# A change to a kernel

A Trainium2 kernel in raw Bass. Each change is traced through the code before it is run; then its result is given, and at the end why.

## The inputs

From the reference program:

~~~python
D_MODEL = 1024
BATCH = 1
SEQ = 2048
DEPTH = 2
DEC_BATCH = 1
DEC_SEQ = 256
PAST_LEN = 128
N_MIXERS = 2
N_ATTN_LAYERS = (DEPTH + 1) // 2
N_FNET_LAYERS = DEPTH // 2
DA_HEADS = 8
DA_HEAD_DIM = D_MODEL // DA_HEADS // 2
DA_V_DIM = 2 * DA_HEAD_DIM
FN_GROUPS = 8
FN_GROUP_DIM = D_MODEL // FN_GROUPS
Q_BLOCK = 128
EPS = 1e-6
SUBLN_EPS = 1e-5
LAMBDA_STD = 0.1
kernel_name = "diffattn_fnet_interleaved_encoder"
_drawn_inputs = setup_inputs
def setup_inputs(seed: int = 0) -> dict:
    key = jax.random.key(seed)
    ks = jax.random.split(key, 16)
    D = D_MODEL
    na, nf = N_ATTN_LAYERS, N_FNET_LAYERS
    nrm = jax.random.normal
    return {
        "x_prompt": nrm(ks[0], (BATCH, SEQ, D), jnp.float32),
        "x_sample": nrm(ks[1], (DEC_BATCH, DEC_SEQ, D), jnp.float32),
        "attn_norm": 1.0 + 0.01 * nrm(ks[2], (na, D), jnp.float32),
        "attn_w_in": nrm(ks[3], (na, D, 4 * D), jnp.float32) * D ** -0.5,
        "attn_lambda_q1": LAMBDA_STD * nrm(ks[4], (na, DA_HEAD_DIM), jnp.float32),
        "attn_lambda_k1": LAMBDA_STD * nrm(ks[5], (na, DA_HEAD_DIM), jnp.float32),
        "attn_lambda_q2": LAMBDA_STD * nrm(ks[6], (na, DA_HEAD_DIM), jnp.float32),
        "attn_lambda_k2": LAMBDA_STD * nrm(ks[7], (na, DA_HEAD_DIM), jnp.float32),
        "attn_subln": 1.0 + 0.01 * nrm(ks[8], (na, DA_V_DIM), jnp.float32),
        "attn_w_out": nrm(ks[9], (na, D, D), jnp.float32) * D ** -0.5,
        "fnet_norm": 1.0 + 0.01 * nrm(ks[10], (nf, D), jnp.float32),
        "fnet_w_in": nrm(ks[11], (nf, D, 2 * D), jnp.float32) * D ** -0.5,
        "fnet_w_out": nrm(ks[12], (nf, D, D), jnp.float32) * D ** -0.5,
        "final_norm": 1.0 + 0.01 * nrm(ks[13], (D,), jnp.float32),
    }
def setup_inputs(seed=0):
    import zlib
    import numpy as np
    out = dict(_drawn_inputs(seed))
    spreads = {}
    factors = {'attn_norm': 5.878,
     'attn_lambda_k1': 3.78,
     'attn_lambda_q2': 3.988,
     'attn_subln': 8.0,
     'fnet_norm': 8.0,
     'final_norm': 5.483}
    for name, (base, spread) in spreads.items():
        noise = np.random.default_rng([zlib.crc32(name.encode()), seed]).standard_normal(out[name].shape)
        drawn = base * np.exp(spread * noise) if base else spread * noise
        out[name] = __import__('jax').numpy.asarray(drawn.astype(out[name].dtype))
    for name, factor in factors.items():
        out[name] = (out[name] * factor).astype(out[name].dtype)
    return out
~~~

## The kernel

This version passes the check below. Parts that the changes do not touch are left out, as marked.

~~~python
import math
from contextlib import ExitStack
import numpy as np
import concourse.bass as bass
from concourse import mybir
F32 = mybir.dt.float32
F32R = mybir.dt.float32r
ALU = mybir.AluOpType
ACT = mybir.ActivationFunctionType
AX_X = mybir.AxisListType.X
P = 128
D = 1024
KB = D // P
S_PROMPT, S_SAMPLE = 2048, 256
T = S_PROMPT + S_SAMPLE
HEADS = 8
HD = 64
GROUP = 512
# ... lines 19 to 26 left out
def wait(eng, sem, value):
    if not (isinstance(value, int) and value <= 0):
        eng.wait_ge(sem, value)
def hold(eng, held, sem, value):
    eng.wait_ge(sem, value)
    eng.sem_inc(held, 1)
def f32(ap):
    return ap.bitcast(F32)
# ... lines 35 to 40 left out
    def sb(self, name, shape, dt=F32):
        return self.stack.enter_context(self.nc.sbuf_tensor(f"{self.tag}_{name}", shape, dt))
    def ps(self, name, shape, dt=F32):
        return self.stack.enter_context(self.nc.psum_tensor(f"{self.tag}_{name}", shape, dt))
    def sem(self, name):
        self.sems.append(self.nc.alloc_semaphore(f"{self.tag}_{name}"))
        return self.sems[-1]
# ... lines 48 to 63 left out
def three_pass(pe, out, a_hi, a_lo, b_hi, b_lo, ks, first=True, last=True):
    mm = None
    for n, k in enumerate(ks):
        pe.matmul(out, a_hi(k), b_hi(k), start=first and n == 0, stop=False)
        pe.matmul(out, a_hi(k), b_lo(k), start=False, stop=False)
        mm = pe.matmul(out, a_lo(k), b_hi(k), start=False, stop=last and n == len(ks) - 1)
    return mm
# ... lines 71 to 108 left out
        stored = [m.sem(f"stored{s}") for s in range(2)]
# ... lines 110 to 143 left out
                def load(j, x):
                    for s in range(2):
                        t = 2 * j + s
                        if rows:
                            sp.wait_ge(transposed, t + 1)
                            sp.dma_start(xr[:, s], x(t)).then_inc(x_in[s], 16)
                        else:
                            sp.wait_ge(x_lo, t + 1)
                            sp.dma_start(x_tile(s), x(t)).then_inc(x_in[s], 16)
# ... lines 153 to 302 left out
def attend_prompt(nc, qk_hi, qk_lo, v_dram, o_dram, consts, lam_vectors):
    S, NB = S_PROMPT, S_PROMPT // P
    PAIR = 2 * P
    NP = NB // 2
    NC = NB // 4
    UNITS = 4 * NB + NC
    with ExitStack() as stack:
# ... lines 310 to 333 left out
        consts_in = m.sem("consts_in")
# ... lines 335 to 351 left out
        pool_held, sp_held = m.sem("pool_held"), m.sem("sp_held")
# ... lines 353 to 361 left out
        def unit(h, q, kind, c):
            n = place[(q, kind, c)]
            return UNITS * h + n - SKIPPED, n % 3, n
# ... lines 365 to 369 left out
        def run(eng, step, heads=HEADS, tail=5):
# ... lines 371 to 377 left out
        with nc.Block() as block:
# ... lines 379 to 406 left out
                def step(h, q, follows):
                    parts = step_parts(h, q)
                    i = NB * h + q
                    if parts["score"] and q % 2 == 0 and (q + 2 < NB or follows):
                        if not (isinstance(i, int) and i == 0):
                            hold(sp, sp_held, scores, 4 * i)
                        nxt = q // 2 + 1
                        load_q(h, nxt) if nxt < NP else load_q(h + 1, 0)
                    if parts["out"]:
                        g = NP * h + q // 2 - 3
                        hold(sp, sp_held, o_copied, g + 1)
                        s = (q // 2 - 3) % 2
                        prev, t0 = (h, (q // 2 - 3) * PAIR) if q >= 6 else (h - 1, (q // 2 - 3 + NP) * PAIR)
                        sp.dma_start(row(o_dram, prev, 0, P, t0, PAIR), o_out[:, s]).then_inc(o_stored[s], 16)
                    if follows and q == 4:
                        hold(sp, sp_held, turns, unit(h, 3, "v", NC - 1)[0] + 1)
                        load_v(h + 1)
                    if follows and q == NB - 1:
                        for n in range(2):
                            hold(sp, sp_held, scores, 4 * i + 2 * n + 2)
                            load_k(h + 1, n)
# ... lines 428 to 439 left out
            def _(pe):
                pe.wait_ge(consts_in, 64)
                def score_map(h, q, n):
# ... lines 443 to 448 left out
                    for c in range(NC):
# ... lines 450 to 457 left out
                        mm = pe.matmul(score[:, c], qb[:, s, n, at:at + P], kb[:, n, cols],
# ... lines 459 to 463 left out
                def turn_weights(h, q):
                    i = NB * h + q - 2
                    pe.wait_ge(weights, i + 1)
                    for c in range(NC):
                        u, b, n = unit(h, q, "w", c)
                        bank_free(u, n, h)
                        for x in range(4):
                            k = 4 * c + x
                            mm = pe.transpose(turned[:, b, x * P:(x + 1) * P],
                                              p0[:, (q - 2) % 4, k * P:(k + 1) * P], ident[:])
                        mm.then_inc(turns, 1)
                def turn_v(h, q, c):
# ... lines 476 to 478 left out
                    for x in range(4):
                        k = 4 * c + x
                        mm = pe.transpose(turned[:, b, x * P:(x + 1) * P], vt[:, k * P:(k + 1) * P], ident[:])
                    mm.then_inc(turns, 1)
                def pair_product(h, q, part):
# ... lines 484 to 486 left out
                    if c == 0:
                        last = unit(h, q - 1, "w", NC - 1) if q else None
# ... lines 489 to 493 left out
                    mm = three_pass(pe, o_acc[:], lambda k: vh[:, k], lambda k: vl[:, k],
# ... lines 495 to 498 left out
                def step(h, q):
                    parts = step_parts(h, q)
                    if parts["score"]:
                        score_map(h, q, 0)
                    if parts["weights"] and (parts["score"] or q < 2):
                        turn_weights(h, q)
                    if parts["score"]:
                        score_map(h, q, 1)
                    for part in range(2):
                        if parts["pairs"] and (parts["score"] or q < 4):
                            pair_product(h, q, part)
                        if parts["score"] and q in (2, 3):
                            turn_v(h, q, 2 * (q - 2) + part)
                run(pe, step)
            @block.scalar
            def _(act):
                lambda_exps(act, lam)
                def take_hi(h, q, kind, c):
                    u, b, _ = unit(h, q, kind, c)
                    act.wait_ge(turns, u + 1)
                    src = turned[:, b].rearrange("p (k t) -> p k t", k=4)
# ... lines 520 to 525 left out
                def exponentials(h, q, n):
# ... lines 527 to 536 left out
                    dst = p0[:, q % 4] if n == 0 else p1[:, q % 2]
# ... lines 538 to 542 left out
                def step(h, q):
                    parts = step_parts(h, q)
                    w = parts["weights"] and (parts["score"] or q < 2)
                    for c in range(3 if w else 0):
                        take_hi(h, q, "w", c)
                    if parts["score"]:
                        exponentials(h, q, 0)
                    if w:
                        take_hi(h, q, "w", 3)
                    if parts["out"]:
                        g = NP * h + q // 2 - 3
                        s = (q // 2 - 3) % 2
                        act.wait_ge(pair_done, g + 1)
                        wait(act, o_stored[s], 16 * (NP // 2 * h + (q // 2 - 3) // 2))
                        act.activation(o_out[:, s], o_acc[:], ACT.Copy).then_inc(o_copied, 1)
                    if parts["score"]:
                        exponentials(h, q, 1)
                        if q in (2, 3):
                            for part in range(2):
                                take_hi(h, q, "v", 2 * (q - 2) + part)
                run(act, step)
            @block.vector
            def _(dve):
# ... lines 566 to 583 left out
                def take_lo(h, q, kind, c):
                    u, b, _ = unit(h, q, kind, c)
                    dve.wait_ge(turned_hi, u + 1)
                    src = turned[:, b].rearrange("p (k t) -> p k t", k=4)
# ... lines 588 to 593 left out
                def step(h, q):
                    parts = step_parts(h, q)
                    i = NB * h + q
                    before = parts["before"] and (parts["score"] or q < 1)
                    if before:
                        inverse_sums(h, q, i - 1, (q - 1) % 2)
                    if parts["score"]:
                        maximum(h, q, 0)
                    if parts["weights"] and (parts["score"] or q < 2):
                        for c in range(NC):
                            take_lo(h, q, "w", c)
                    if parts["score"]:
                        maximum(h, q, 1)
                    if before:
                        dve.wait_ge(p1_scaled, i)
                        a = p0[:, (q - 1) % 4]
                        dve.scalar_tensor_tensor(out=a, in0=a, scalar=inv_sum[:, (q - 1) % 2, 0:1],
                                                 in1=p1[:, (q - 1) % 2], op0=ALU.mult,
                                                 op1=ALU.add).then_inc(weights, 1)
                    if parts["score"] and q in (2, 3):
                        for part in range(2):
                            take_lo(h, q, "v", 2 * (q - 2) + part)
                run(dve, step)
            @block.gpsimd
            def _(pool):
                pool.wait_ge(lam["done"], 2)
                def step(h, q):
                    parts = step_parts(h, q)
                    if not (parts["before"] and (parts["score"] or q < 1)):
                        return
                    b = p1[:, (q - 1) % 2]
                    hold(pool, pool_held, inverses, NB * h + q)
                    pool.tensor_scalar(b, b, inv_sum[:, (q - 1) % 2, 1:2], lam["neg"][:, 0:1],
                                       ALU.mult, ALU.mult).then_inc(p1_scaled, 1)
                run(pool, step)
def attend_sample(nc, qk_hi, qk_lo, v_dram, o_dram, consts, lam_vectors):
    S, NB, T0 = S_SAMPLE, S_SAMPLE // P, S_PROMPT
    with ExitStack() as stack:
# ... lines 632 to 655 left out
        consts_in = m.sem("consts_in")
# ... lines 657 to 674 left out
        with nc.Block() as block:
            @block.sync
            def _(sp):
# ... lines 678 to 706 left out
            def _(pe):
                pe.wait_ge(consts_in, 96)
                for h in range(HEADS + 1):
                    s = h % 2
                    if h < HEADS:
                        pe.wait_ge(head_in[s], 256 * (h // 2 + 1))
                        wait(pe, exps, 4 * (h - 1))
                        for n in range(2):
                            for q in range(NB):
# ... lines 716 to 719 left out
                                mm = pe.matmul(out, qb[:, s, n, at], kb[:, s, n], start=False, stop=True)
                        mm.then_inc(scores, 1)
                        wait(pe, v_lo, h)
                        for k in range(NB):
                            mm = pe.transpose(turned_v[:, k * P:(k + 1) * P], vt[:, s, k * P:(k + 1) * P], ident[:])
                        mm.then_inc(v_turned, 1)
                    if h >= 1:
# ... lines 727 to 729 left out
                        for k in range(NB):
                            for q in range(NB):
                                mm = pe.transpose(turned_w[:, (NB * k + q) * P:(NB * k + q + 1) * P],
# ... lines 733 to 740 left out
            def _(act):
# ... lines 742 to 764 left out
            def _(dve):
                lambda_dots(dve, lam)
                lambda_negative(dve, lam)
                for h in range(HEADS + 1):
# ... lines 769 to 778 left out
                    if h >= 1:
# ... lines 780 to 785 left out
                        dve.tensor_tensor(wtl[:, s].rearrange("p k t -> p (k t)"), turned_w[:],
                                          f32(wth[:, s].rearrange("p k t -> p (k t)")), ALU.subtract).then_inc(w_lo, 1)
# ... lines 788 to 792 left out
            def _(pool):
# ... lines 794 to 800 left out
WIDE = 384
def project_out(nc, tag, w_dram, branch, gate, residuals, ident_dram, out, subln=None, final_norm=None):
    NGR = T // WIDE
    TT = WIDE // P
    with ExitStack() as stack:
# ... lines 806 to 820 left out
        ah = m.sb("ah", [P, 2, KB, WIDE], F32R)
        al = m.sb("al", [P, 2, KB, WIDE], F32R)
# ... lines 823 to 826 left out
        consts_in = m.sem("consts_in")
# ... lines 828 to 843 left out
        stored = [m.sem(f"stored{s}") for s in range(2)]
# ... lines 845 to 875 left out
        def has(i):
            full = not isinstance(i, int)
            return (full or i < NGR, full or 1 <= i <= NGR, final_norm is not None and (full or i >= 2))
        def cols(src, k, g):
            return src[k, :, bass.ds(g * WIDE, WIDE)]
        with nc.Block() as block:
            @block.sync
            def _(sp):
                if subln is not None:
                    sp.dma_start(row_w[:], subln).then_inc(consts_in, 16)
                if final_norm is not None:
                    sp.dma_start(ident[:], ident_dram).then_inc(consts_in, 16)
                    sp.dma_start(fn[:], final_norm).then_inc(consts_in, 16)
# ... lines 889 to 892 left out
                def step(i, s):
                    prep, mult, finish = has(i)
                    for k in range(KB):
# ... lines 896 to 900 left out
                        if mult:
                            n = KB * (i - 1) + k
                            wait(sp, added, n - 1)
                            for r, src in enumerate(residuals):
                                sp.dma_start(res[:, k % 2, r], cols(src, k, i - 1)).then_inc(res_in[k % 2], 16)
                            if final_norm is None and not (isinstance(n, int) and n == 0):
                                sp.wait_ge(added, n)
                                kk, g = ((k - 1) % KB, i - 1 if k else i - 2)
                                sp.dma_start(cols(out, kk, g), x_out[:, kk % 2]).then_inc(stored[kk % 2], 16)
                        if finish and k % 2 == 0 and 0 < k <= 2 * TT:
                            tt = k // 2 - 1
                            sp.wait_ge(rows_done, 2 * (TT * (i - 2) + tt) + 4)
                            dst, at = finish_rows(i, tt)
                            sp.dma_start(dst[at, :], rows[:, (TT * s + tt) % 2]).then_inc(stored[(TT * s + tt) % 2], 16)
                    if final_norm is None and isinstance(i, int) and i == NGR:
                        sp.wait_ge(added, KB * NGR)
                        sp.dma_start(cols(out, KB - 1, NGR - 1), x_out[:, 1]).then_inc(stored[1], 16)
                def finish_rows(i, tt):
                    if isinstance(i, int):
                        tok = (i - 2) * WIDE + tt * P
                        return (out[0], slice(tok, tok + P)) if tok < S_PROMPT else \
                            (out[1], slice(tok - S_PROMPT, tok - S_PROMPT + P))
                    return out[0], bass.ds((i - 2) * WIDE + tt * P, P)
                run(sp, step)
                each = KB * NGR // 2 if final_norm is None else NT // 2
                for s in range(2):
                    sp.wait_ge(stored[s], 16 * each)
            @block.gpsimd
            def _(pool):
                held = m.sem("pool_held")
                def step(i, s):
                    if not has(i)[0]:
                        return
                    for k in range(KB):
                        n = KB * i + k
                        if subln is not None:
                            pool.wait_ge(normalised, n + 1)
                        else:
                            pool.wait_ge(unit_in[k % 2], 32 * (KB // 2 * i + k // 2 + 1))
                        wait(pool, a_hi, n - 1)
                        wait(pool, a_lo, n - 1)
                        pool.tensor_tensor(act_in[:, k % 2], normed[:, k % 2] if subln is not None else b_in[:, k % 2],
                                           g_in[:, k % 2], ALU.mult).then_inc(gated, 1)
                        pool.wait_ge(a_hi, n + 1)
                        pool.tensor_tensor(al[:, s, k], act_in[:, k % 2], f32(ah[:, s, k]),
                                           ALU.subtract).then_inc(a_lo, 1)
                run(pool, step)
            @block.tensor
            def _(pe):
                pe.wait_ge(consts_set, 3)
                if final_norm is not None:
                    pe.wait_ge(consts_in, 32)
                def token_sum(i, s):
                    pe.wait_ge(totals, KB * (i - 1))
                    wait(pe, token_roots, i - 2)
                    for tt in range(TT):
                        mm = pe.matmul(sums[:, 0, 2 * tt:2 * tt + 2], total[:, s, tt * P:(tt + 1) * P],
                                       ones[:, 0:2], start=True, stop=True)
                    mm.then_inc(token_sums, 1)
                def turn(i, s, n):
                    tt, half = divmod(n, 2)
# ... lines 962 to 965 left out
                    for x in range(4):
                        mm = pe.transpose(turned[:, n % 2, x * P:(x + 1) * P],
                                          x2g[:, s, 4 * half + x, tt * P:(tt + 1) * P], ident[:])
                    mm.then_inc(turns, 1)
                def step(i, s):
                    prep, mult, finish = has(i)
                    if finish:
                        token_sum(i, s)
                    for k in range(KB):
                        if mult:
                            n = KB * (i - 1) + k
                            if k == 0:
                                pe.wait_ge(a_lo, KB * i)
                            if isinstance(i, int) and i == 1:
                                pe.wait_ge(w_lo, KB)
                            wait(pe, added, n - 3)
                            o = 1 - s
                            three_pass(pe, acc[:, k % 4, :WIDE], lambda x: wh[:, x, k * P:(k + 1) * P],
                                       lambda x: wl[:, x, k * P:(k + 1) * P], lambda x: ah[:, o, x],
                                       lambda x: al[:, o, x], range(KB)).then_inc(products, 1)
                        if finish and k < 2 * TT:
                            turn(i, s, k)
                        if prep and subln is not None:
                            n = KB * i + k
                            pe.wait_ge(squared, n + 1)
                            wait(pe, rooted, n - 1)
                            pe.matmul(sums[:, k % 2, :WIDE], ones[:], sq[:, k % 2], start=True,
                                      stop=True).then_inc(summed, 1)
                run(pe, step)
            @block.scalar
            def _(act):
                act.wait_ge(consts_set, 3)
                for k in range(KB):
                    act.wait_ge(weights_in[k % 2], 16 * (k // 2 + 1))
                    act.activation(wh[:, k], raw[:, k % 2], ACT.Copy, scale=row_w[:, 0:1]).then_inc(w_hi, 1)
                if final_norm is not None:
                    act.wait_ge(consts_in, 32)
# ... lines 1003 to 1007 left out
                def step(i, s):
# ... lines 1009 to 1013 left out
                    for k in range(KB):
# ... lines 1015 to 1021 left out
                        if prep:
# ... lines 1023 to 1025 left out
                            act.activation(ah[:, s, k], act_in[:, k % 2], ACT.Copy).then_inc(a_hi, 1)
                        if mult and final_norm is not None:
# ... lines 1028 to 1031 left out
                            act.activation(x2g[:, o, k], x2[:, k % 2], ACT.Copy, scale=fn[:, k:k + 1]).then_inc(x2_scaled, 1)
# ... lines 1033 to 1036 left out
            def _(dve):
# ... lines 1038 to 1041 left out
                else:
                    dve.wait_ge(consts_in, 16)
# ... lines 1044 to 1046 left out
                if final_norm is not None:
                    dve.sem_inc(rows_done, 2)
                for k in range(KB):
# ... lines 1050 to 1054 left out
                    dve.tensor_tensor(wl[:, k], wg[:], f32(wh[:, k]), ALU.subtract).then_inc(w_lo, 1)
                def rows_out(i, s, n):
                    tt, half = divmod(n, 2)
# ... lines 1058 to 1060 left out
                    if half == 0:
                        before = 3 * ((i - 2) // 2) if isinstance(i, int) else (i - 2 - s) // 2 * 3
                        wait(dve, stored[slot], 16 * (before + (TT * s + tt) // 2))
                    dve.tensor_scalar(rows[:, slot, half * GROUP:(half + 1) * GROUP], turned[:, n % 2],
                                      rstd[:, s, tt:tt + 1], None, ALU.mult).then_inc(rows_done, 1)
                def step(i, s):
# ... lines 1067 to 1070 left out
                    for k in range(KB):
# ... lines 1072 to 1079 left out
                        if mult:
# ... lines 1081 to 1084 left out
                            src = acc[:, k % 4, :WIDE]
                            if final_norm is None:
                                dve.tensor_tensor(tmp[:, k % 2], src, res[:, k % 2, 0], ALU.add).then_inc(half_added, 1)
                                dve.wait_ge(half_added, n + 1)
                                wait(dve, stored[k % 2], 16 * (KB // 2 * (i - 1) + k // 2))
                                dve.tensor_tensor(x_out[:, k % 2], tmp[:, k % 2], res[:, k % 2, 1],
                                                  ALU.add).then_inc(added, 1)
                            else:
                                wait(dve, x2_squared, n - 1)
                                dve.tensor_tensor(x2[:, k % 2], src, res[:, k % 2, 0], ALU.add).then_inc(added, 1)
                                dve.wait_ge(x2_squared, n + 1)
                                if k == 0:
                                    wait(dve, token_sums, i - 2)
                                    dve.tensor_copy(total[:, o], x2sq[:, 0]).then_inc(totals, 1)
                                else:
                                    dve.wait_ge(totals, n)
                                    dve.tensor_tensor(total[:, o], total[:, o], x2sq[:, k % 2], ALU.add).then_inc(totals, 1)
                        if finish and k < 2 * TT:
                            if k == 0:
                                dve.wait_ge(token_inv, i - 1)
                            rows_out(i, s, k)
                run(dve, step)
def round12(a):
    def cut(x):
        m, e = np.frexp(x)
        return np.ldexp(np.rint(m * 4096) / 4096, e)
    hi = cut(a)
    return hi.astype(np.float32), cut(a - hi).astype(np.float32)
def fourier_constants():
    c = np.arange(P)
    turn = 2 * np.pi * np.outer(c, c) / P
    out = {}
    out["chan"] = np.stack(round12(np.concatenate([np.cos(turn), np.sin(turn)], 1)))
    S, H = S_PROMPT, S_PROMPT // 4
    norm = 1.0 / math.sqrt(S * P)
    t, k = np.arange(H)[:, None], np.arange(H)[None, :]
    alt = (-1.0) ** np.arange(H)
    odd_sin = np.sin(np.pi * (2 * k + 1) * t / (S // 2))
    odd_sin[0] = alt
    kinds = np.stack([np.cos(2 * np.pi * k * t / (S // 2)), np.cos(np.pi * (2 * k + 1) * t / (S // 2)),
                      np.sin(2 * np.pi * k * t / (S // 2)), odd_sin]) * norm
    out["time"] = np.stack(round12(kinds))
    extra = np.zeros((P, H))
    extra[0] = alt * norm
    out["extra"] = extra.astype(np.float32)
    nyq = np.zeros((5, P, 2))
    nyq[:4] = (alt * norm).reshape(4, P, 1)
    nyq[4, 0] = norm
    out["nyquist"] = np.ascontiguousarray(nyq.transpose(1, 0, 2)).astype(np.float32)
    S = S_SAMPLE
    t = np.arange(S)
    turn = 2 * np.pi * np.outer(t, t) / S
    out["short"] = np.stack(round12(np.stack([np.cos(turn), -np.sin(turn)]) / math.sqrt(S * P)))
    return {k: np.ascontiguousarray(v) for k, v in out.items()}
def fourier_prompt(nc, u_dram, f_dram, consts):
    S, H = S_PROMPT, S_PROMPT // 4
    TB = H // P
    NBK = 4 * TB + 1
    UN = (NBK + 3) // 4
    EXTRA = 4 * TB
    with ExitStack() as stack:
        m = Memory(nc, stack, "fp")
        th = m.sb("th", [P, 4, TB, H], F32R)
        tl = m.sb("tl", [P, 4, TB, H], F32R)
        extra = m.sb("extra", [P, H], F32R)
        nyq = m.sb("nyq", [P, TB + 1, 2], F32R)
        ch = m.sb("ch", [P, 2 * P], F32R)
        cl = m.sb("cl", [P, 2 * P], F32R)
        u = m.sb("u", [P, 2, S])
# ... lines 1154 to 1161 stand in the diff
        f = m.sb("f", [P, 2, S])
        chan = m.ps("chan", [P, 2, GROUP])
        time = m.ps("time", [P, 4, H])
        ny = m.ps("ny", [P, 2])
        sp_held = m.sem("sp_held")
        consts_in = m.sem("consts_in")
        zeroed = m.sem("zeroed")
        u_in = [m.sem(f"u_in{s}") for s in range(2)]
        ends = m.sem("ends")
        halves = m.sem("halves")
        mids = m.sem("mids")
        folds = m.sem("folds")
        f_hi = m.sem("f_hi")
        f_lo = m.sem("f_lo")
        chans = m.sem("chans")
        c_hi = m.sem("c_hi")
        c_lo = m.sem("c_lo")
        times = m.sem("times")
        x_copied = m.sem("x_copied")
        f_done = m.sem("f_done")
# ... lines 1182 to 1304 stand in the diff
                        near, far = even[:, 0:quarter], even[:, half:quarter:-1]
                        dve.tensor_tensor(blocks(0), near, far, ALU.add).then_inc(folds, 1)
                        dve.tensor_tensor(blocks(1), near, far, ALU.subtract).then_inc(folds, 1)
                        near, far = odd[:, 1:quarter], odd[:, half - 1:quarter:-1]
                        dve.tensor_tensor(blocks(2)[:, 1:], near, far, ALU.subtract).then_inc(folds, 1)
                        dve.tensor_tensor(blocks(3)[:, 1:], near, far, ALU.add).then_inc(folds, 1)
                        dve.tensor_copy(fold[:, EXTRA, 0:1], even[:, quarter:quarter + 1]).then_inc(mids, 1)
# ... lines 1312 to 1338 stand in the diff
    with ExitStack() as stack:
        m = Memory(nc, stack, "fs")
        th = m.sb("th", [P, 2, TB, S], F32R)
        tl = m.sb("tl", [P, 2, TB, S], F32R)
        ch = m.sb("ch", [P, 2 * P], F32R)
        cl = m.sb("cl", [P, 2 * P], F32R)
        u = m.sb("u", [P, HEADS, S])
        uh = m.sb("uh", [P, HEADS, S], F32R)
        ul = m.sb("ul", [P, HEADS, S], F32R)
        ah = m.sb("ah", [P, 2, TB, 2 * P], F32R)
        al = m.sb("al", [P, 2, TB, 2 * P], F32R)
        f = m.sb("f", [P, HEADS, S])
        chan = m.ps("chan", [P, 2, TB * 2 * P])
        out = m.ps("out", [P, 2, GROUP])
        consts_in, u_in, u_hi, u_lo = (m.sem(x) for x in ("consts_in", "u_in", "u_hi", "u_lo"))
        chans, c_hi, c_lo = (m.sem(x) for x in ("chans", "c_hi", "c_lo"))
        sums, copied, stored = (m.sem(x) for x in ("sums", "copied", "stored"))
        with nc.Block() as block:
            @block.sync
            def _(sp):
                sp.dma_start(u[:], u_dram[:, :, T0:T].rearrange("a p t -> p a t")).then_inc(u_in, 16)
                for dst, src in ((ch, consts["chan"][0]), (cl, consts["chan"][1])):
                    sp.dma_start(f32(dst[:]), src).then_inc(consts_in, 16)
                for kind in range(2):
                    for dst, part in ((th, 0), (tl, 1)):
                        sp.dma_start(f32(dst[:, kind]),
                                     consts["short"][part, kind].rearrange("(b p) k -> p b k", p=P)).then_inc(consts_in, 16)
                sp.wait_ge(copied, HEADS)
                sp.dma_start(f_dram[:, :, T0:T].rearrange("a p t -> p a t"), f[:]).then_inc(stored, 16)
                sp.wait_ge(stored, 16)
            @block.tensor
            def _(pe):
                pe.wait_ge(consts_in, 16 * 6)
                pe.wait_ge(u_lo, 1)
                for i in range(HEADS + 1):
                    s = i % 2
                    if i < HEADS:
                        wait(pe, c_lo, i - 1)
                        for b in range(TB):
                            at = slice(b * P, (b + 1) * P)
                            mm = three_pass(pe, chan[:, s, b * 2 * P:(b + 1) * 2 * P], lambda k: uh[:, i, at],
                                            lambda k: ul[:, i, at], lambda k: ch[:], lambda k: cl[:], range(1))
                        mm.then_inc(chans, 1)
                    if i >= 1:
                        o = 1 - s
                        pe.wait_ge(c_lo, i)
                        wait(pe, copied, i - 2)
                        three_pass(pe, out[:, o, :S], lambda x: ah[:, o, x // 2, (x % 2) * P:(x % 2 + 1) * P],
                                   lambda x: al[:, o, x // 2, (x % 2) * P:(x % 2 + 1) * P],
                                   lambda x: th[:, x % 2, x // 2], lambda x: tl[:, x % 2, x // 2],
                                   range(2 * TB)).then_inc(sums, 1)
            @block.scalar
            def _(act):
                act.wait_ge(u_in, 16)
                act.activation(uh[:], u[:], ACT.Copy).then_inc(u_hi, 1)
                for i in range(HEADS + 1):
                    if i < HEADS:
                        act.wait_ge(chans, i + 1)
                        wait(act, sums, i - 1)
                        act.activation(ah[:, i % 2].rearrange("p b c -> p (b c)"), chan[:, i % 2],
                                       ACT.Copy).then_inc(c_hi, 1)
                    if i >= 1:
                        act.wait_ge(sums, i)
                        act.activation(f[:, i - 1], out[:, (i - 1) % 2, :S], ACT.Copy).then_inc(copied, 1)
            @block.vector
            def _(dve):
                dve.wait_ge(u_hi, 1)
                dve.tensor_tensor(ul[:], u[:], f32(uh[:]), ALU.subtract).then_inc(u_lo, 1)
                for i in range(HEADS):
                    dve.wait_ge(c_hi, i + 1)
                    dve.tensor_tensor(al[:, i % 2].rearrange("p b c -> p (b c)"), chan[:, i % 2],
                                      f32(ah[:, i % 2].rearrange("p b c -> p (b c)")), ALU.subtract).then_inc(c_lo, 1)
def encoder(nc, x_prompt, x_sample, attn_norm, attn_w_in, lq1, lk1, lq2, lk2, attn_subln, attn_w_out,
            fnet_norm, fnet_w_in, fnet_w_out, final_norm, const_in, y_prompt, y_sample):
    def scratch(name, shape):
        return nc.dram_tensor(name, shape, F32, kind="Internal").ap()
    consts = {k: scratch(f"const_{k}", list(v.shape)) for k, v in const_in.items()}
# ... lines 1416 to 1421 left out
    copied = nc.alloc_semaphore("consts_copied")
    with nc.Block() as block:
        @block.sync
        def _(sp):
            for k in const_in:
                sp.dma_start(consts[k], const_in[k]).then_inc(copied, 16)
            sp.wait_ge(copied, 16 * len(const_in))
    lam = (lq1, lk1, lq2, lk2)
    project_resident(nc, "ia", attn_w_in, attn_norm, const_in["ident"],
                     [(2 * HEADS, "split", (qk_hi, qk_lo)), (HEADS, "plain", (v,)), (HEADS, "silu", (attn_gate,))],
                     ("rows", x_prompt[0], x_sample[0]), spill=(xh, xl))
    attend_prompt(nc, qk_hi, qk_lo, v, o, consts, lam)
    attend_sample(nc, qk_hi, qk_lo, v, o, consts, lam)
# ... lines 1435 to 1437 left out
    fourier_prompt(nc, u, f, consts)
    fourier_sample(nc, u, f, consts)
# ... lines 1440 to 1449 left out
        return nc.dram_tensor(name, a.shape, mybir.dt.from_np(a.dtype), kind="ExternalInput").ap()
# ... lines 1451 to 1464 left out
~~~

## The check

Each version is built for the chip and then run in the instruction-level simulator with its race detector on. The run must end, and the outputs must be finite and agree with the reference within bounds. A version can fail by a data race, a semaphore race, a deadlock, NaN or inf, wrong values, a read of memory that it has not written, or a refusal by the build. The simulator fills memory that was never written with NaN and refuses most reads of bytes that still belong to an earlier tile. The race detector takes semaphore waits and drains, with what follows from them, as order. Queue order serves between TensorE's matmuls and transposes, except in the row-tile case below; on another engine it does not order a compute instruction's write after an earlier compute instruction's read, whatever the distance. It also counts as data races, when nothing orders them, two engines on one PSUM bank and 32-partition quadrant, reads included; two matmuls from different row tiles of one tiling mode into one bank and quadrant; and two Pool instructions in which different Q7 cores both read or both write the same 16 partitions, the cores being counted from each operand's start partition. A wait on an engine's compute instruction covers its earlier compute instructions. Most reads of SBUF or PSUM bytes last written under another tensor's name are refused, padding included.

## Change 1, to the kernel above

~~~diff
--- before.py
+++ after.py
@@ -1154,8 +1154,8 @@
         even = m.sb("even", [P, S // 2 + 1])
         odd = m.sb("odd", [P, S // 2])
         fold = m.sb("fold", [P, NBK, P])
-        fh = m.sb("fh", [P, NBK, P], F32R)
-        fl = m.sb("fl", [P, NBK, P], F32R)
+        fh = m.sb("fh", [P, 2, NBK, P], F32R)
+        fl = m.sb("fl", [P, 2, NBK, P], F32R)
         ah = m.sb("ah", [P, 2, NBK, P], F32R)
         al = m.sb("al", [P, 2, NBK, P], F32R)
         xs = m.sb("xs", [P, 2, H])
@@ -1182,123 +1182,181 @@
         stored = [m.sem(f"stored{s}") for s in range(2)]
         def run(eng, step):
             step(0, 0)
+            step(1, 1)
             with eng.Fori(0, HEADS // 2 - 1) as j:
-                step(2 * j + 1, 1)
                 step(2 * j + 2, 0)
-            step(HEADS - 1, 1)
+                step(2 * j + 3, 1)
             step(HEADS, 0)
-        def first(i):
-            return not isinstance(i, int) or i < HEADS
-        def second(i):
-            return not isinstance(i, int) or i >= 1
+            step(HEADS + 1, 1)
+        def stages(i):
+            if not isinstance(i, int):
+                return True, True, True
+            return i < HEADS, 1 <= i <= HEADS, i >= 2
+        def loads(i, s):
+            return 16 * (i // 2) + 16 if isinstance(i, int) else 16 * ((i - s) // 2) + 16
         with nc.Block() as block:
             @block.sync
             def _(sp):
+                for s in range(2):
+                    sp.sem_inc(stored[s], 16)
                 def load(i, s):
-                    if first(i):
-                        if not isinstance(i, int):
-                            hold(sp, sp_held, ends, i - 1)
-                            hold(sp, sp_held, halves, 2 * (i - 1))
-                        else:
-                            wait(sp, ends, i - 1)
-                            wait(sp, halves, 2 * (i - 1))
-                        sp.dma_start(u[:, s], u_dram[bass.ds(i, 1), :, 0:S].rearrange("a p t -> p (a t)")).then_inc(u_in[s], 16)
+                    if isinstance(i, int):
+                        wait(sp, ends, i - 1)
+                        wait(sp, halves, 2 * (i - 1))
+                    else:
+                        hold(sp, sp_held, ends, i - 1)
+                        hold(sp, sp_held, halves, 2 * (i - 1))
+                    sp.dma_start(u[:, s], u_dram[bass.ds(i, 1), :, 0:S].rearrange("a p t -> p (a t)")).then_inc(u_in[s], 16)
                 load(0, 0)
+                load(1, 1)
                 for dst, src in ((ch, consts["chan"][0]), (cl, consts["chan"][1])):
                     sp.dma_start(f32(dst[:]), src).then_inc(consts_in, 16)
                 for kind in range(4):
+                    if kind == 2:
+                        sp.dma_start(f32(extra[:]), consts["extra"]).then_inc(consts_in, 16)
+                        sp.dma_start(f32(nyq[:]), consts["nyquist"]).then_inc(consts_in, 16)
                     for dst, part in ((th, 0), (tl, 1)):
                         sp.dma_start(f32(dst[:, kind]),
                                      consts["time"][part, kind].rearrange("(b p) k -> p b k", p=P)).then_inc(consts_in, 16)
-                sp.dma_start(f32(extra[:]), consts["extra"]).then_inc(consts_in, 16)
-                sp.dma_start(f32(nyq[:]), consts["nyquist"]).then_inc(consts_in, 16)
                 def step(i, s):
-                    if not (isinstance(i, int) and i == 0):
+                    folding, _, timing = stages(i)
+                    if folding and not (isinstance(i, int) and i < 2):
                         load(i, s)
-                    if second(i):
+                    if timing:
                         hold(sp, sp_held, f_done, 4 * i)
-                        sp.dma_start(f_dram[bass.ds(i - 1, 1), :, 0:S].rearrange("a p t -> p (a t)"),
-                                     f[:, 1 - s]).then_inc(stored[1 - s], 16)
+                        sp.dma_start(f_dram[bass.ds(i - 2, 1), :, 0:S].rearrange("a p t -> p (a t)"),
+                                     f[:, s]).then_inc(stored[s], 16)
                 run(sp, step)
                 for s in range(2):
-                    sp.wait_ge(stored[s], 16 * HEADS // 2)
+                    sp.wait_ge(stored[s], 16 * (HEADS // 2 + 1))
             @block.tensor
             def _(pe):
-                pe.wait_ge(consts_in, 16 * 12)
                 def step(i, s):
-                    if first(i):
-                        pe.wait_ge(f_lo, i + 1)
-                        for n in range(UN):
-                            wait(pe, c_lo, UN * i + n - 1)
-                            for b in range(4 * n, min(4 * n + 4, NBK)):
-                                cos = b < 2 * TB or b == EXTRA
-                                part = slice(0, P) if cos else slice(P, 2 * P)
-                                mm = three_pass(pe, chan[:, (UN * s + n) % 2, (b % 4) * P:(b % 4 + 1) * P],
-                                                lambda k: fh[:, b], lambda k: fl[:, b],
-                                                lambda k: ch[:, part], lambda k: cl[:, part], range(1))
-                            mm.then_inc(chans, 1)
-                    if second(i):
-                        o = 1 - s
-                        pe.wait_ge(c_lo, UN * i)
-                        wait(pe, x_copied, 3 * (i - 1))
-                        for kind in range(2):
-                            three_pass(pe, time[:, kind], lambda k: ah[:, o, TB * kind + k],
-                                       lambda k: al[:, o, TB * kind + k], lambda k: th[:, kind, k],
-                                       lambda k: tl[:, kind, k], range(TB), last=kind == 1)
-                            if kind == 0:
-                                pe.matmul(time[:, 0], ah[:, o, EXTRA], extra[:], start=False, stop=False)
-                                pe.matmul(time[:, 0], al[:, o, EXTRA], extra[:], start=False, stop=True)
+                    _, channel, timing = stages(i)
+                    g, o = i - 2, s
+                    at_start = isinstance(i, int)
+                    def unit(n):
+                        if not channel:
+                            return
+                        wait(pe, c_lo, UN * (i - 1) + n - 1)
+                        for b in range(4 * n, min(4 * n + 4, NBK)):
+                            cos = b < 2 * TB or b == EXTRA
+                            part = slice(0, P) if cos else slice(P, 2 * P)
+                            mm = three_pass(pe, chan[:, (UN * (1 - s) + n) % 2, (b % 4) * P:(b % 4 + 1) * P],
+                                            lambda k: fh[:, 1 - s, b], lambda k: fl[:, 1 - s, b],
+                                            lambda k: ch[:, part], lambda k: cl[:, part], range(1))
+                        mm.then_inc(chans, 1)
+                    def over_time(kind):
+                        if not timing:
+                            return
+                        mm = three_pass(pe, time[:, kind], lambda k: ah[:, o, TB * kind + k],
+                                        lambda k: al[:, o, TB * kind + k], lambda k: th[:, kind, k],
+                                        lambda k: tl[:, kind, k], range(TB), last=kind > 0)
+                        if kind == 0:
+                            pe.matmul(time[:, 0], ah[:, o, EXTRA], extra[:], start=False, stop=False)
+                            pe.matmul(time[:, 0], al[:, o, EXTRA], extra[:], start=False, stop=True)
+                        if kind > 1:
+                            mm.then_inc(times, 1)
+                    if at_start and i == 1:
+                        pe.wait_ge(consts_in, 16 * 2)
+                    if channel:
+                        pe.wait_ge(f_lo, i)
+                    if at_start and i == 2 or not at_start and s == 0:
+                        pe.wait_ge(consts_in, 16 * 12)
+                    unit(0)
+                    unit(1)
+                    if timing:
+                        pe.wait_ge(c_lo, UN * (i - 1))
+                        pe.wait_ge(x_copied, 3 * (i - 1))
+                    over_time(0)
+                    unit(2)
+                    over_time(1)
+                    if timing:
                         for n, b in enumerate([0, 1, 2, 3, EXTRA]):
                             pe.matmul(ny[:], ah[:, o, b], nyq[:, n], start=n == 0, stop=False)
                             mm = pe.matmul(ny[:], al[:, o, b], nyq[:, n], start=False, stop=b == EXTRA)
                         mm.then_inc(times, 1)
-                        wait(pe, f_done, 4 * (i - 1))
-                        for kind in (2, 3):
-                            three_pass(pe, time[:, kind], lambda k: ah[:, o, TB * kind + k],
-                                       lambda k: al[:, o, TB * kind + k], lambda k: th[:, kind, k],
-                                       lambda k: tl[:, kind, k], range(TB)).then_inc(times, 1)
+                    unit(3)
+                    if timing:
+                        pe.wait_ge(f_done, 4 * (i - 1))
+                    over_time(2)
+                    unit(4)
+                    over_time(3)
                 run(pe, step)
             @block.scalar
             def _(act):
+                act.sem_inc(x_copied, 3)
                 def step(i, s):
-                    if first(i):
-                        act.wait_ge(u_in[s], 16 * (i // 2) + 16 if isinstance(i, int) else 16 * ((i - s) // 2) + 16)
+                    folding, channel, timing = stages(i)
+                    def split(n):
+                        if channel:
+                            act.wait_ge(chans, UN * (i - 1) + n + 1)
+                            if n == 0 and not (isinstance(i, int) and i < 3):
+                                act.wait_ge(times, 3 * (i - 2))
+                            w = min(4, NBK - 4 * n)
+                            act.activation(ah[:, 1 - s, 4 * n:4 * n + w].rearrange("p b t -> p (b t)"),
+                                           chan[:, (UN * (1 - s) + n) % 2, :w * P], ACT.Copy).then_inc(c_hi, 1)
+                    split(0)
+                    split(1)
+                    if folding:
+                        act.wait_ge(u_in[s], loads(i, s))
                         wait(act, folds, 5 * i)
                         act.activation(even[:, 0:S // 2 + 1:S // 2], u[:, s, 0:S // 2 + 1:S // 2], ACT.Copy).then_inc(ends, 1)
-                        act.wait_ge(folds, 5 * i + 5)
-                        wait(act, chans, UN * i)
-                        act.activation(fh[:], fold[:], ACT.Copy).then_inc(f_hi, 1)
-                    if first(i):
-                        for n in range(UN):
-                            act.wait_ge(chans, UN * i + n + 1)
-                            w = min(4, NBK - 4 * n)
-                            act.activation(ah[:, s, 4 * n:4 * n + w].rearrange("p b t -> p (b t)"),
-                                           chan[:, (UN * s + n) % 2, :w * P], ACT.Copy).then_inc(c_hi, 1)
-                    if second(i):
-                        o = 1 - s
-                        act.wait_ge(times, 3 * (i - 1) + 1)
-                        wait(act, f_done, 4 * (i - 1))
+                    split(2)
+                    if timing:
+                        act.wait_ge(times, 3 * (i - 2) + 1)
+                        act.wait_ge(f_done, 4 * (i - 1))
                         for kind in range(2):
                             act.activation(xs[:, kind], time[:, kind], ACT.Copy).then_inc(x_copied, 1)
-                        before = (i - 1 - o) // 2
-                        wait(act, stored[o], 16 * before)
-                        act.activation(f[:, o, S // 2:S // 2 + 1], ny[:, 0:1], ACT.Copy).then_inc(x_copied, 1)
+                        act.wait_ge(stored[s], loads(i, s) - 16)
+                        act.activation(f[:, s, S // 2:S // 2 + 1], ny[:, 0:1], ACT.Copy).then_inc(x_copied, 1)
+                    split(3)
+                    if folding:
+                        act.wait_ge(folds, 5 * i + 5)
+                        wait(act, chans, UN * (i - 1))
+                        act.activation(fh[:, s], fold[:], ACT.Copy).then_inc(f_hi, 1)
+                    split(4)
                 run(act, step)
             @block.vector
             def _(dve):
                 dve.memset(fold[:], 0.0).then_inc(zeroed, 1)
                 dve.memset(odd[:], 0.0).then_inc(zeroed, 1)
+                dve.sem_inc(f_done, 4)
                 dve.wait_ge(zeroed, 2)
                 def blocks(kind):
                     return fold[:, TB * kind:TB * kind + TB].rearrange("p b t -> p (b t)")
                 def step(i, s):
                     half, quarter = S // 2, S // 4
-                    if first(i):
-                        dve.wait_ge(u_in[s], 16 * (i // 2) + 16 if isinstance(i, int) else 16 * ((i - s) // 2) + 16)
+                    folding, channel, timing = stages(i)
+                    def split(n):
+                        if channel:
+                            dve.wait_ge(c_hi, UN * (i - 1) + n + 1)
+                            w = min(4, NBK - 4 * n)
+                            dve.tensor_tensor(al[:, 1 - s, 4 * n:4 * n + w].rearrange("p b t -> p (b t)"),
+                                              chan[:, (UN * (1 - s) + n) % 2, :w * P],
+                                              f32(ah[:, 1 - s, 4 * n:4 * n + w].rearrange("p b t -> p (b t)")),
+                                              ALU.subtract).then_inc(c_lo, 1)
+                    def output(n):
+                        if not timing:
+                            return
+                        g = f[:, s]
+                        dve.wait_ge(x_copied, 3 * i)
+                        dve.wait_ge(times, 3 * (i - 2) + 2 + n)
+                        y = time[:, 2 + n]
+                        dve.tensor_tensor(g[:, n:half:2], xs[:, n], y, ALU.subtract).then_inc(f_done, 1)
+                        skip = 1 - n
+                        dve.tensor_tensor(g[:, S - 2 + n:half:-2], xs[:, n, skip:], y[:, skip:],
+                                          ALU.add).then_inc(f_done, 1)
+                    split(0)
+                    split(1)
+                    if folding:
+                        dve.wait_ge(u_in[s], loads(i, s))
                         wait(dve, folds, 5 * i)
                         there, back = u[:, s, 1:half], u[:, s, S - 1:half:-1]
                         dve.tensor_tensor(even[:, 1:half], there, back, ALU.add).then_inc(halves, 1)
                         dve.tensor_tensor(odd[:, 1:half], there, back, ALU.subtract).then_inc(halves, 1)
+                    split(2)
+                    if folding:
                         dve.wait_ge(halves, 2 * i + 2)
                         dve.wait_ge(ends, i + 1)
                         wait(dve, f_lo, i)
@@ -1312,27 +1370,13 @@
                         dve.tensor_copy(blocks(3)[:, 0:1], odd[:, quarter:quarter + 1]).then_inc(mids, 1)
                         dve.wait_ge(mids, 2 * i + 2)
                         dve.sem_inc(folds, 1)
+                    split(3)
+                    output(0)
+                    if folding:
                         dve.wait_ge(f_hi, i + 1)
-                        dve.tensor_tensor(fl[:], fold[:], f32(fh[:]), ALU.subtract).then_inc(f_lo, 1)
-                    if first(i):
-                        for n in range(UN):
-                            dve.wait_ge(c_hi, UN * i + n + 1)
-                            w = min(4, NBK - 4 * n)
-                            dve.tensor_tensor(al[:, s, 4 * n:4 * n + w].rearrange("p b t -> p (b t)"),
-                                              chan[:, (UN * s + n) % 2, :w * P],
-                                              f32(ah[:, s, 4 * n:4 * n + w].rearrange("p b t -> p (b t)")),
-                                              ALU.subtract).then_inc(c_lo, 1)
-                    if second(i):
-                        o = 1 - s
-                        g = f[:, o]
-                        for n in range(2):
-                            dve.wait_ge(x_copied, 3 * i)
-                            dve.wait_ge(times, 3 * (i - 1) + 2 + n)
-                            y = time[:, 2 + n]
-                            dve.tensor_tensor(g[:, n:half:2], xs[:, n], y, ALU.subtract).then_inc(f_done, 1)
-                            skip = 1 - n
-                            dve.tensor_tensor(g[:, S - 2 + n:half:-2], xs[:, n, skip:], y[:, skip:],
-                                              ALU.add).then_inc(f_done, 1)
+                        dve.tensor_tensor(fl[:, s], fold[:], f32(fh[:, s]), ALU.subtract).then_inc(f_lo, 1)
+                    split(4)
+                    output(1)
                 run(dve, step)
 def fourier_sample(nc, u_dram, f_dram, consts):
     S, TB, T0 = S_SAMPLE, S_SAMPLE // P, S_PROMPT
~~~

### Trace

1. The hunks in order, without judgement.
- Hunk 1: `fh` and `fl` become `[P, 2, NBK, P]` F32R, two slots by head parity.
- `run`: `step(0,0)`, `step(1,1)`, then the Fori with i = 2..7, then `step(8,0)` and `step(9,1)`. `stages(i)` gives fold head i, channel product of head i-1, time product of head i-2. `loads` gives the `u_in` count.
- Sync: `sem_inc(stored[s], 16)`; two early loads of `u`; `extra` and `nyq` moved between kinds 1 and 2; store of head i-2 from `f[:, s]`; the final wait grows by 16.
- Tensor: the opening `consts_in` wait is replaced by one for 32 at i = 1 and one for 192 from i = 2; units are interleaved with `time` and `ny` products.
- Scalar: `sem_inc(x_copied, 3)`, and the splits are spread out.
- Vector: `sem_inc(f_done, 4)`, splits spread out, outputs for head i-2.

2. Space. NBK = 17, so one slot is 8704 bytes per partition. Sum: `th`+`tl` 65536, `extra` 2048, `nyq` 40, `ch`+`cl` 2048, `u` 16384, `even` 4100, `odd` 4096, `fold` 8704, `fh`+`fl`+`ah`+`al` 69632, `xs` 4096, `f` 16384. The total is 193068 bytes, below about 208 KiB. PSUM is unchanged: 2 + 4 + 1 banks. This closes.

3. Input loads. `load(0)` and `load(1)` skip their waits, since the values are at most 0, and fill different slots. `load(2)` needs `ends` 1 and `halves` 2, both produced by head 0. `u_in[0]` then goes to 32, and `loads(2,0)` is 32. Only one load per slot is in flight. This closes.

4. Fold slots. At step i ACT writes `fh[:, s]` after `wait(act, chans, UN * (i - 1))`. At i = 2 that is 5, which is all of head 0's units, the previous readers of slot 0. DVE writes `fl[:, s]` after `f_hi >= i + 1`, which follows that wait. PE reads head i-1 after `f_lo >= i`. `fold` is rewritten after `f_lo >= i`, which covers both of its readers. This closes.

5. Channel banks. The global unit is 5(i-1)+n and the bank is `(UN * (1 - s) + n) % 2`. At i = 1, unit 0 takes bank 1-s = 0 with 5*0; at i = 2, s = 0, unit 5 takes bank 1. Parity is consistent. PE waits for `c_lo` of unit u-2, and DVE reads only after `c_hi`, so engines take turns on a bank.
Is `ah[:, 1 - s]` still being read? ACT waits `times >= 3(i-2)`: at i = 3 that is 3, the end of head 0's time products from slot 0, which head 2 now overwrites. This closes.

6. Time and output counts. At step 2 PE waits `x_copied >= 3`, met by the offset; at step 3 it waits 6, after step 2's three copies. `f_done` is 4 at first, 8 after step 2, and 36 after step 9; SP waits 8 at i = 2 and 36 at i = 9. ACT waits `stored[s] >= 16` at i = 2 and 32 at i = 4. The final wait is 80 = 16 + 4*16. The values agree.

7. Is there a cycle? PE `unit(2)` needs DVE `split(0)`, `unit(3)` needs `split(1)`, and `unit(4)` needs `split(2)`, which only waits on `u_in` and earlier folds. ACT's `times >= 3(i-2)+1` comes from `ny`, which precedes `unit(3)`. DVE `output(0)` needs kind 2, issued before `unit(4)`. ACT's `fh` needs `folds`, which DVE completes before `split(3)`. No cycle is found. At i = 8 and i = 9 the folding and channel parts drop out consistently on all engines.

8. `stored` is raised before its first DMA. The Trainium skill's DMA page says a DMA semaphore must be 0 at first DMA use, so this line departs from that rule. As counts, the first store is issued only after `f_done >= 8`, which follows ACT's `stored >= 16` wait, so that wait is met by the `sem_inc` alone. No ambiguity of count follows; the rule itself remains a smaller risk.

9. The constants. Before the change PE waited for all 12: `pe.wait_ge(consts_in, 16 * 12)`. Now at i = 1 it runs `pe.wait_ge(consts_in, 16 * 2)`, and `unit(0)` reads `ch[:]` and `cl[:, part]`.
SP issues `ch`, `cl`, `th[0]`, `tl[0]`, `th[1]`, `tl[1]`, `extra`, `nyq`, and so on, all with `.then_inc(consts_in, 16)` and with no wait between them. Can other increments reach 32 first?

10. The Trainium skill's DMA page answers: completion is not FIFO per issuing engine, and two DMAs in flight on one semaphore let a later DMA's early completions fill the count. Twelve DMAs may contribute to 32 here, so a count of 32 does not name `ch` and `cl`. A mix of partial increments from `th[0]` can also meet it.
Does some other wait order those two loads? PE's other wait, `f_lo >= 1`, derives from `u_in[0]`, `ends`, `halves`, `folds` and `f_hi`; none depends on `consts_in`. That the loads of `ch` and `cl` are small and early is timing, not order. The 192 wait comes at i = 2, after step 1's reads.

11. The 192 wait itself is the sum of all twelve and is sound for `th`, `tl`, `extra` and `nyq`. Step 1 has no time product, so only `ch` and `cl` are exposed.

12. Ranking. The certain fault is the prefix wait for 32 on a semaphore that ten further unordered DMAs also raise; it exists on every schedule because nothing holds those DMAs until PE has passed. The reads of `ch` and `cl` are unordered as a consequence, but the wait is the first thing a detector meets. The nonzero start of `stored` ranks below. The forecast is a semaphore race on `consts_in`.

Verdict before the run: it fails with a semaphore race (chance of passing: 9 in 100).

### Result

The version failed with a semaphore race.

~~~text
SemaphoreRace: PE (I-12064) waits for semaphore $102 fp_consts_in >= 32, which can be met by SP (I-11986) (incremented it to 16), SP (I-11987) (incremented it to 32) and also by SP (I-11996) (incremented it to 176), SP (I-11997) (incremented it to 192): on hardware the wait may pass after either.
~~~

## Trying a fix

Steps 9 and 10 found this fault. The wait of PE (I-12064) for `fp_consts_in` at 32 can be met by I-11986 and I-11987, the loads of `ch` and `cl`, or by I-11996 and I-11997, the last two of twelve. A repair can count the first two loads apart.

~~~diff
--- before.py
+++ after.py
@@ -1165,4 +1165,5 @@
         ny = m.ps("ny", [P, 2])
         sp_held = m.sem("sp_held")
+        chan_in = m.sem("chan_in")
         consts_in = m.sem("consts_in")
         zeroed = m.sem("zeroed")
@@ -1211,5 +1212,5 @@
                 load(1, 1)
                 for dst, src in ((ch, consts["chan"][0]), (cl, consts["chan"][1])):
-                    sp.dma_start(f32(dst[:]), src).then_inc(consts_in, 16)
+                    sp.dma_start(f32(dst[:]), src).then_inc(chan_in, 16)
                 for kind in range(4):
                     if kind == 2:
@@ -1259,9 +1260,9 @@
                             mm.then_inc(times, 1)
                     if at_start and i == 1:
-                        pe.wait_ge(consts_in, 16 * 2)
+                        pe.wait_ge(chan_in, 16 * 2)
                     if channel:
                         pe.wait_ge(f_lo, i)
                     if at_start and i == 2 or not at_start and s == 0:
-                        pe.wait_ge(consts_in, 16 * 12)
+                        pe.wait_ge(consts_in, 16 * 10)
                     unit(0)
                     unit(1)
~~~

`chan_in` receives only the loads of `ch` and `cl`, so 32 is its full total. `consts_in` keeps eight loads of `th` and `tl` plus `extra` and `nyq`, so its full total is 160. Both waits then name all their DMAs. One more semaphore is needed. The nonzero start of `stored` remains, and a fault later in the interleaved steps could have been hidden. The recounted waits show none, so a pass is likely. Chance of passing: 86 in 100.

The patched version passed the check.

The run confirms that the wait for 32 on the shared semaphore was the fault, and nothing further was reported; the patched version was not run on a chip. The patch cures it: both waits now ask for the full count of their own DMAs. It costs one more semaphore and gives up no overlap: the two early loads and the early channel product stay.

## Why change 1 failed

The rule is in the Trainium skill's DMA page: completion is not FIFO per issuing engine, and DMAs in flight on one semaphore fill each other's counts, with stale reads observed on trn2. A chip could therefore multiply by constants that have not landed; that was not run. Before the change, `pe.wait_ge(consts_in, 16 * 12)` protected these reads: it asked for the full total before any product, and a full total has one meaning.

The trace in hindsight. The forecast before the run was right, and steps 9 and 10 decided it.

Step 7 is false where it says of `split(2)` that it "only waits on `u_in` and earlier folds": it also runs `dve.wait_ge(c_hi, UN * (i - 1) + n + 1)`, so it needs ACT's `split(2)` and PE's `unit(2)`. Both precede `unit(4)`, so no cycle follows. Its last sentence is loose as well: by `1 <= i <= HEADS` the channel part still runs at i = 8, for head 7, where only folding drops out; both are absent only at i = 9. Step 9 misquotes one read: `unit(0)` reads `ch[:, part]`, the first P columns, not `ch[:]`. The fault is the same.

The patched version keeps the early raise of `stored` in step 8 and passes, so the check does not object to it; the DMA page's rule of zero at first use stays unsettled for a chip. The pass also agrees with the space, slot and count checks in steps 2 to 6.

To carry over. When a change turns one wait for the full total of a DMA semaphore into an earlier wait for part of it, check every DMA on that semaphore that the partial count does not include. It is safe if it is ordered after the wait or after the full completion of the DMAs that the wait counts. If it is ordered after neither, order it so or give the early group its own semaphore.
